# A change to a kernel

A Trainium2 kernel in Tile. Each change is traced through the code before it is run; then its result is given, and at the end why.

## The inputs

From the reference program:

~~~python
D_MODEL = 1024
BATCH = 1
SEQ = 256
DEPTH = 1
DEC_BATCH = 1
DEC_SEQ = 512
PAST_LEN = 128
PLE_DIM = 256
N_ATTN_HEADS = 8
ATTN_HEAD_DIM = 64
ATTN_WIDTH = N_ATTN_HEADS * ATTN_HEAD_DIM
DILATED_PATTERNS = ((128, 1), (512, 4), (2048, 16))
REL_BUCKETS = 32
REL_MAX_DISTANCE = 1024
SSD_HEADS = 8
SSD_HEAD_DIM = 64
SSD_INNER = SSD_HEADS * SSD_HEAD_DIM
SSD_GROUPS = 2
SSD_STATE = 128
SSD_CONV = 5
SSD_CHUNK = 128
CONV_DIM = SSD_INNER + 2 * SSD_GROUPS * SSD_STATE
MIX_WIDTH = ATTN_WIDTH + SSD_INNER
IN_PROJ = 3 * ATTN_WIDTH + SSD_INNER + CONV_DIM + 2 * SSD_HEADS
PROJ_SPLITS = (ATTN_WIDTH, 2 * ATTN_WIDTH, 3 * ATTN_WIDTH, 3 * ATTN_WIDTH + SSD_INNER, 3 * ATTN_WIDTH + SSD_INNER + CONV_DIM)
N_EXPERTS = 16
EXPERT_FF = 2816
CAPACITY_FACTOR = 2
EPS = 1e-6
kernel_name = 'hybrid_dilated_ssd_expert_choice_encoder'
_drawn_inputs = setup_inputs
def setup_inputs(seed: int = 0) -> dict:
    key = jax.random.key(seed)
    ks = jax.random.split(key, 24)
    f32 = jnp.float32
    nrm = lambda k, shape, scale: jax.random.normal(k, shape, f32) * scale
    gain = lambda k, shape: 1.0 + 0.05 * jax.random.normal(k, shape, f32)
    dt0 = jnp.exp(jax.random.uniform(ks[10], (DEPTH, 2, SSD_HEADS), f32, math.log(1e-3), math.log(1e-1)))
    return {
        'x_prompt': nrm(ks[0], (BATCH, SEQ, D_MODEL), 1.0),
        'x_sample': nrm(ks[1], (DEC_BATCH, DEC_SEQ, D_MODEL), 1.0),
        'p_prompt': nrm(ks[2], (DEPTH, BATCH, SEQ, PLE_DIM), 1.0),
        'p_sample': nrm(ks[3], (DEPTH, DEC_BATCH, DEC_SEQ, PLE_DIM), 1.0),
        'rel_bias': nrm(ks[4], (REL_BUCKETS, N_ATTN_HEADS), 0.2),
        'g_mix': gain(ks[5], (DEPTH, D_MODEL)),
        'w_in': nrm(ks[6], (DEPTH, D_MODEL, IN_PROJ), D_MODEL ** -0.5),
        'conv_w': nrm(ks[7], (DEPTH, SSD_CONV, CONV_DIM), SSD_CONV ** -0.5),
        'conv_b': nrm(ks[8], (DEPTH, CONV_DIM), 0.02),
        'dt_bias': dt0 + jnp.log(-jnp.expm1(-dt0)),
        'a_log': jnp.log(jax.random.uniform(ks[9], (DEPTH, 2, SSD_HEADS), f32, 1.0, 16.0)),
        'd_skip': gain(ks[11], (DEPTH, SSD_HEADS)),
        'g_ssd': gain(ks[12], (DEPTH, SSD_INNER)),
        'w_out': nrm(ks[13], (DEPTH, MIX_WIDTH, D_MODEL), MIX_WIDTH ** -0.5),
        'g_ffn': gain(ks[14], (DEPTH, D_MODEL)),
        'w_router': nrm(ks[15], (DEPTH, D_MODEL, N_EXPERTS), D_MODEL ** -0.5),
        'w_gate': nrm(ks[16], (DEPTH, N_EXPERTS, D_MODEL, EXPERT_FF), D_MODEL ** -0.5),
        'w_up': nrm(ks[17], (DEPTH, N_EXPERTS, D_MODEL, EXPERT_FF), D_MODEL ** -0.5),
        'w_down': nrm(ks[18], (DEPTH, N_EXPERTS, EXPERT_FF, D_MODEL), EXPERT_FF ** -0.5),
        'g_pg': gain(ks[19], (DEPTH, D_MODEL)),
        'w_pg': nrm(ks[20], (DEPTH, D_MODEL, D_MODEL), D_MODEL ** -0.5),
        'w_ple': nrm(ks[21], (DEPTH, PLE_DIM, D_MODEL), PLE_DIM ** -0.5),
        'g_ple': gain(ks[22], (DEPTH, D_MODEL)),
        'g_final': gain(ks[23], (D_MODEL,)),
    }
def setup_inputs(seed=0):
    import zlib
    import numpy as np
    out = dict(_drawn_inputs(seed))
    spreads = {}
    factors = {'rel_bias': 3.078, 'd_skip': 2.88, 'g_pg': 7.25, 'g_ple': 2.845, 'conv_b': 3.048}
    for name, (base, spread) in spreads.items():
        noise = np.random.default_rng([zlib.crc32(name.encode()), seed]).standard_normal(out[name].shape)
        drawn = base * np.exp(spread * noise) if base else spread * noise
        out[name] = __import__('jax').numpy.asarray(drawn.astype(out[name].dtype))
    for name, factor in factors.items():
        out[name] = (out[name] * factor).astype(out[name].dtype)
    return out
~~~

## The kernel

This version passes the check below. Parts that the changes do not touch are left out, as marked.

~~~python
import math
from contextlib import ExitStack
import numpy as np
import concourse.bass as bass
import concourse.tile as tile
# ... lines 6 to 11 stand in the diff
AF = mybir.ActivationFunctionType
ALU = mybir.AluOpType
AX = mybir.AxisListType
PSUM = bass.MemoryType.PSUM
DRAM = bass.MemoryType.DRAM
P = 128
D = 1024
KD = D // P
NT = 6
T = NT * P
GROUPS = ((2, 4), (0, 2))
H = 8
HD = 64
W = 512
FF = 2816
NE = 16
NC_E = FF // 256
CAPS = (64, 32)
NS = 96
PLE = 256
# ... lines 32 to 34 left out
class Group:
    def __init__(self, i):
        self.i = i
        self.t0, self.nt = GROUPS[i]
        self.n = self.nt * P
# ... lines 40 to 74 stand in the diff
        while self.n_split < self.n_use + n and self.split():
            pass
# ... lines 77 to 87 stand in the diff
                 g_final, c_masks, c_table, c_rows, y_prompt, y_sample):
    nc, E = tc.nc, mybir.EngineType
    S, Q = Group(0), Group(1)
    def rows(prompt, sample, t):
        return prompt[t * P:(t + 1) * P, :] if t < 2 else sample[(t - 2) * P:(t - 1) * P, :]
    x_rows = lambda t: rows(x_prompt[0], x_sample[0], t)
    p_rows = lambda t: rows(p_prompt[0, 0], p_sample[0, 0], t)
    y_rows = lambda t: rows(y_prompt[0], y_sample[0], t)
    def row_bcast(v, n):
        return bass.AP(tensor=v.tensor, offset=v.offset, ap=[[0, P], [1, n]])
    def pool(name, side):
# ... lines 99 to 125 stand in the diff
    def bank(tag, bufs):
        return psum.tile([P, 512], F32, tag=tag, bufs=bufs, name=tag)
    pA = lambda: bank("pA", 2)
    pB = lambda: bank("pB", 3)
    pT = lambda: bank("pT", 2)
    pO = lambda: bank("pO", 1)
    masks = cpool.tile([P, 6, P], F32, name="masks")
    ident, u_le, u_ge, m_gt, m_lt, ones = (masks[:, i, :] for i in range(6))
    mhalf = cpool.tile([P, 2], F32, name="mhalf")
    rowc = cpool.tile([64, 18], F32, name="rowc")
    feat = cpool.tile([P, 48], F32, name="feat")
    dtb = cpool.tile([P, 2 * H], F32, name="dtb")
    a_neg = cpool.tile([P, 2 * H], F32, name="a_neg")
    dsk = cpool.tile([P, H], F32, name="dsk")
    wr = cpool.tile([P, KD, NE], F32, name="wr")
    gate_s = cpool.tile([NS, NE], F32, name="gate_s")
    idx_i = cpool.tile([NS, NE], I32, name="idx_i")
    tbl = dram.tile([H, 1024], F32, name="tbl")
# ... lines 144 to 150 stand in the diff
        nc.tensor.matmul(out, lhsT=sh, rhs=ml, start=False, stop=False)
        nc.tensor.matmul(out, lhsT=sl, rhs=mh, start=False, stop=last)
    def rstd_of(p, ss, n, width):
        r = p.tile([P, n], F32, tag="rstd", bufs=3, name="rstd")
        nc.vector.tensor_scalar(r, ss, 1.0 / width, EPS, op0=ALU.mult, op1=ALU.add)
        nc.gpsimd.tensor_tensor(r, r, mhalf[:, :n], op=ALU.pow)
        return r
    def sumsq(p, src, scr):
# ... lines 159 to 166 stand in the diff
    def split_to(hi, lo, src):
        nc.scalar.activation(hi, src, AF.Copy)
        nc.vector.tensor_tensor(lo, src, hi, op=ALU.subtract)
    def heads(ap):
        return ap.rearrange("p (h e) -> p h e", e=HD)
    def bc(ap, n):
        return ap.unsqueeze(2).to_broadcast([ap.shape[0], ap.shape[1], n])
    pending, later = [], []
    def flush():
        due = pending + later
        pending.clear()
        later.clear()
        for f in due:
            g = f()
            if g:
                later.append(g)
    def drive(dense, side, per, keep=3):
        due = 0.0
        for unit, evac in dense:
            flush()
            due += per
            while due >= 1.0:
                due -= 1.0
                next(side, None)
            unit()
            pending.append(evac)
            ws.ahead(keep)
    def urgent(gen, offset=2000):
        while True:
            with tc.high_priority(offset=offset):
                if next(gen, gen) is gen:
                    return
            yield
    def chain(*gens):
        for gn in gens:
            yield from gn
    def beside(*gens):
        gens = list(gens)
        while gens:
            for gn in gens[:]:
                if next(gn, gens) is gens:
                    gens.remove(gn)
            yield
# ... lines 210 to 216 left out
        st, tok = {}, slice(0, g.n)
        for u, (m, n) in enumerate(m_list):
            res = {}
            def unit(u=u, m=m, n=n, res=res):
                if u == 0:
                    st["i"], st["w"] = ws.get()
                wh, wl = st["w"]
                res["o"] = o = pA()[:n, :g.n]
                for k in range(KD):
                    mm3(o, (wh[:, k, m:m + n], wl[:, k, m:m + n]), g.hk(k, tok), k == 0, k == KD - 1)
                if u == len(m_list) - 1:
                    ws.free(st["i"])
            yield unit, lambda res=res, m=m: evac(m, res["o"])
    def tok_units(g, evac):
        st = {}
        for t in range(g.nt):
            res = {}
            def unit(t=t, res=res):
                if t == 0:
                    st["i"], st["w"] = ws.get()
                wh, wl = st["w"]
                res["o"] = o = pA()[:, :256]
                for k in range(KD):
                    mm3(o, g.hk(k, slice(t * P, (t + 1) * P)), (wh[:, k, :], wl[:, k, :]), k == 0, k == KD - 1)
                if t == g.nt - 1:
                    ws.free(st["i"])
            yield unit, lambda res=res, t=t: evac(t, res["o"])
    two = [(0, P), (P, P)]
# ... lines 245 to 274 left out
    def units_z(g, func):
        for c in range(2):
            yield from tok_units(g, lambda t, o, c=c: (nc.scalar.activation(
                g.zs[:, t, c * 256:(c + 1) * 256], o, func), None)[1])
    def units_q(g):
        for c in range(2):
            yield from feat_units(g, two, lambda m, o, c=c: (nc.vector.tensor_scalar(
                g.qT[:, 2 * c + m // P, :], o, HD ** -0.5, None, op0=ALU.mult), None)[1])
    def units_k(g):
        for c in range(2):
            yield from feat_units(g, two, lambda m, o, c=c: (nc.scalar.activation(
                g.kT[:, 2 * c + m // P, :], o, AF.Copy), None)[1])
    def units_v(g):
        for c in range(2):
            yield from tok_units(g, lambda t, o, c=c: (nc.scalar.activation(
                g.v[:, t, c * 256:(c + 1) * 256], o, AF.Copy), None)[1])
    def steps_of_dt(g, q2):
        nt = g.nt
# ... lines 293 to 296 left out
        nc.scalar.activation(u, u, AF.Exp, scale=-1.0)
# ... lines 298 to 313 left out
    def ssd(g, q2):
        nt, n = g.nt, g.n
# ... lines 316 to 342 left out
        sums = q2.tile([P, 3, nt, 2 * H], F32, name="sums")
# ... lines 344 to 355 left out
        xm = q2.tile([P, n], F32, tag="ad", bufs=1, name="xmv")[:64]
# ... lines 357 to 370 left out
        rts = {}
# ... lines 372 to 374 left out
                r = q2.tile([64, 4, P], F32R, tag="rt", bufs=4 if nt > 2 else 2, name="rt")
# ... lines 376 to 417 left out
        for j in range(2 * nt + 4):
# ... lines 419 to 474 left out
            if k == 1 and 0 <= tp_ < nt:
# ... lines 476 to 478 left out
                for kk in range(2):
                    nc.scalar.activation(tmp[:, kk * 256:(kk + 1) * 256], y[:, kk * 256:(kk + 1) * 256], AF.Square,
                                         accum_out=ss[:, kk:kk + 1])
                r = rstd_of(q2, ss, 2, 256)
                for kk in range(2):
                    s_ = slice(kk * 256, (kk + 1) * 256)
# ... lines 485 to 487 left out
    def attn(g, q2, look):
        nt, n, depth = g.nt, g.n, 2 * look + 2
# ... lines 490 to 492 left out
        def stack(i, j):
# ... lines 494 to 501 left out
            nc.scalar.activation(k1[own], g.kT[own, i, :], AF.Copy)
            nc.scalar.activation(qs[own], g.qT[own, i, :], AF.Copy)
            nc.gpsimd.tensor_tensor(k2[own], g.kT[own, i, :], k1[own], op=ALU.subtract)
            nc.gpsimd.tensor_tensor(ql[own], g.qT[own, i, :], qs[own], op=ALU.subtract)
# ... lines 506 to 508 left out
            st8[i, j] = qs, k1, k2, s
        for i in range(look):
            for j in range(2):
# ... lines 512 to 518 stand in the diff
            if s < len(slots):
                i, t = slots[s]
                for j in range(2):
                    qs, k1, k2, _ = st8[i, j]
                    p = pB()
                    nc.tensor.matmul(p[:, :n], lhsT=qs[:, t * P:(t + 1) * P], rhs=k1, start=True, stop=False)
                    nc.tensor.matmul(p[:, :n], lhsT=qs[:, t * P:(t + 1) * P], rhs=k2, start=False, stop=True)
                    pl.append(p)
            pp = []
            if 0 <= s - 2 < len(slots):
                for j in range(2):
                    p = pT()
                    for k in range(nt):
                        nc.tensor.transpose(p[:, k * P:(k + 1) * P], lgs[s - 2][j][:, k * P:(k + 1) * P], ident)
                    pp.append(p[:, :n].rearrange("p (j q) -> p j q", j=nt))
            if 0 <= s - 3 < len(slots):
# ... lines 535 to 552 stand in the diff
                    nc.vector.tensor_scalar(st[:, 1:2], st[:, 0:1], -1.0, None, op0=ALU.mult)
                    nc.scalar.activation(lg, lg, AF.Exp, bias=st[:, 1:2], accum_out=st[:, 2:3])
                    lgs[s].append(lg)
                    sts.append(st)
            if pp:
# ... lines 558 to 616 stand in the diff
        for k in range(KD):
# ... lines 618 to 659 stand in the diff
        def load(t):
            pes[t] = pw.tile([P, PLE], F32, tag="pe", bufs=2, name="pe")
# ... lines 662 to 678 stand in the diff
                if c == 0 and t + 1 < NT:
                    turn(t + 1)
# ... lines 681 to 694 stand in the diff
    hqs = pool("hqs", "right")
    qtmp = pool("qtmp", "left")
    tp = pool("setup", "left")
    ht = [hts.tile([P, KD, S.n], F32R, name=f"h{i}") for i in range(2)]
    hq = [hqs.tile([P, KD, Q.n], F32R, name=f"hq{i}") for i in range(2)]
# ... lines 700 to 706 stand in the diff
    Q.zs = qtmp.tile([P, Q.nt, W], F32, name="zsq")
    Q.dtr = qtmp.tile([P, Q.nt, 2 * H], F32, name="dtrq")
    Q.xp = [qtmp.tile([P, Q.n + 4], F32, name=f"xpq{b}") for b in range(2)]
    Q.dtraw = qtmp.tile([16, Q.n], F32, name="dtrawq")
    gm = nrm.tile([P, D], F32, name="gm")
    def load_x(t):
        xt = nrm.tile([P, D], F32, tag="xt", bufs=2, name="xt")
        nc.sync.dma_start(xt, x_rows(t))
        return xt
    def norm_x(xt):
        norm(xt, gm, nrm.tile([P, D], F32, tag="scr", bufs=1, name="scr"))
    mview = c_masks.rearrange("p (m s) -> p m s", m=6)
    xq = [load_x(Q.t0)]
# ... lines 720 to 727 stand in the diff
    nc.scalar.activation(warm, mhalf, AF.Square)
    def setup():
        fr = tp.tile([48, P], F32, name="fr")
        gf = tp.tile([KD, P], F32, name="gf")
# ... lines 732 to 736 left out
        nc.sync.dma_start(dtb, row_bcast(dt_bias[0].rearrange("a h -> (a h)"), 2 * H))
# ... lines 738 to 756 left out
        for c0, n in ((0, 512), (512, 511)):
# ... lines 758 to 766 left out
    def norm_s():
        for t in range(S.nt):
            xt = load_x(S.t0 + t)
# ... lines 770 to 775 left out
    prep = setup()
    next(prep)
    for t in range(2):
        norm_x(xq[t])
        turn_in(Q, t, xq[t], 0)
        turn_in(Q, t, xq[t], 4)
    ws.ahead(1)
    next(prep)
    drive(units_xbc(Q, False), beside(prep, steps_of_dt(Q, qtmp)), 1)
    tp.release()
    x_s = norm_s()
    drive(units_z(Q, AF.Silu), beside(skews(), x_s), 2)
# ... lines 788 to 794 stand in the diff
    flush()
    p2.release()
    qtmp.release()
    hqs.release()
    nrm.release()
# ... lines 800 to 805 stand in the diff
    S.dtr = sbc.tile([P, S.nt, 2 * H], F32, name="dtr")
    S.xp = [xps.tile([P, S.n + 4], F32, name=f"xp{b}") for b in range(2)]
    S.dtraw = xps.tile([16, S.n], F32, name="dtraw")
    p2 = pool("attq", "right")
# ... lines 810 to 816 stand in the diff
    flush()
    for j in range(4):
        for t_ in (S.xsT, S.bcT):
            nc.scalar.activation(t_[:, j], t_[:, j], AF.Silu)
    p2.release()
    xps.release()
    qkvq.release()
    sst = pool("ssdt", "left")
# ... lines 825 to 831 stand in the diff
        flush()
    flush()
    sst.release()
# ... lines 835 to 1017 stand in the diff
    l, s = i[:, None], i[None, :]
    m = np.stack([l == s, l <= s, l >= s, l > s, l < s, np.ones((P, P), bool)], axis=1)
    return np.ascontiguousarray(m.reshape(P, 6 * P).astype(np.float32))
def _rows():
# ... lines 1022 to 1024 left out
    return np.ascontiguousarray(np.concatenate([var[:, None], 1.0 - var[:, None], sel], axis=1))
# ... lines 1026 to 1041 left out
def kernel(**inputs):
# ... lines 1043 to 1048 left out
    for name, a in given:
        arrays[f"in_{name}"] = a
        args.append(nc.dram_tensor(f"in_{name}", a.shape, mybir.dt.from_np(a.dtype), kind="ExternalInput").ap())
    for i, (shape, dtype) in enumerate(_OUTS):
        args.append(nc.dram_tensor(f"out_{i}", shape, mybir.dt.from_np(np.dtype(dtype)), kind="ExternalOutput").ap())
# ... lines 1054 to 1057 left out
~~~

## The check

Each version is built for the chip and then run in the instruction-level simulator with its race detector on. The run must end, and the outputs must be finite and agree with the reference within bounds. A version can fail by a data race, a semaphore race, a deadlock, NaN or inf, wrong values, a read of memory that it has not written, or a refusal by the build. The simulator fills memory that was never written with NaN and refuses most reads of bytes that still belong to an earlier tile. Tile gives a tile its slot at its first write; tiles of one tag take their slots in the order in which the code first writes them, while other ready work may be reordered; a deadlock over slots is found when the kernel is built.

## Change 1, to the kernel above

~~~diff
--- before.py
+++ after.py
@@ -6,6 +6,7 @@
 from concourse import mybir
 from concourse._compat import with_exitstack
 F32 = mybir.dt.float32
+BF16 = mybir.dt.bfloat16
 F32R = mybir.dt.float32r
 I32 = mybir.dt.int32
 U32 = mybir.dt.uint32
@@ -40,35 +41,47 @@
 class Stream:
     def __init__(self, nc, items):
         self.nc, self.items = nc, items
-        self.raw_free, self.hl_free, self.raw, self.hl = [], [], {}, {}
+        self.free_raw, self.free_pairs, self.raw, self.hl = [], [], {}, {}
         self.n_dma = self.n_split = self.n_use = 0
-    def add_raw(self, pool, tags):
-        self.raw_free += [(pool, t) for t in tags]
+        self.retired, self.joining = None, (None, [])
+    def add(self, pool, n_raw, n_pairs=0):
+        self.free_raw += [(pool, f"r{i}") for i in range(n_raw)]
+        self.free_pairs += [((pool, f"h{i}"), (pool, f"l{i}")) for i in range(n_pairs)]
         self.pump()
-    def add_hl(self, pool, tags):
-        self.hl_free += [(pool, t) for t in tags]
+    def join(self, pool):
+        self.joining = pool, []
+    def retire(self, pool):
+        self.free_raw = [s for s in self.free_raw if s[0] is not pool]
+        self.retired = pool
+    def tile(self, slot, i, dtype):
+        k, n = self.items[i][1:]
+        t = slot[0].tile([P, 2048], dtype, tag=slot[1], bufs=1, name="ws")
+        return t[:, :k * n].rearrange("p (k n) -> p k n", k=k)
     def pump(self):
-        while self.raw_free and self.n_dma < len(self.items):
-            pool, tag = self.raw_free.pop(0)
-            src, k, n = self.items[self.n_dma]
-            r = pool.tile([P, 2048], F32, tag=tag, bufs=1, name="raw")
-            r = r[:, :k * n].rearrange("p (k n) -> p k n", k=k)
-            self.nc.sync.dma_start(r, src)
-            self.raw[self.n_dma] = r, (pool, tag)
+        while self.free_raw and self.n_dma < len(self.items):
+            s = self.free_raw.pop(0)
+            t = self.tile(s, self.n_dma, F32)
+            self.nc.sync.dma_start(t, self.items[self.n_dma][0])
+            self.raw[self.n_dma] = t, s
             self.n_dma += 1
     def split(self):
-        if self.n_split >= self.n_dma or not self.hl_free:
+        i = self.n_split
+        if i >= self.n_dma or not self.free_pairs:
             return False
-        r, slot = self.raw.pop(self.n_split)
-        k, n = r.shape[1], r.shape[2]
-        pool, tag = self.hl_free.pop(0)
-        hi, lo = (pool.tile([P, 2048], F32R, tag=tag + x, bufs=1, name="w" + x)[:, :k * n].rearrange(
-            "p (k n) -> p k n", k=k) for x in "hl")
-        self.nc.scalar.activation(hi, r, AF.Copy)
-        self.nc.vector.tensor_tensor(lo, r, hi, op=ALU.subtract)
-        self.hl[self.n_split] = (hi, lo), (pool, tag)
+        pair = self.free_pairs.pop(0)
+        hi, lo = (self.tile(s, i, F32R) for s in pair)
+        raw, s = self.raw.pop(i)
+        self.nc.scalar.activation(hi, raw, AF.Copy)
+        self.nc.vector.tensor_tensor(lo, raw, hi, op=ALU.subtract)
+        self.hl[i] = (hi, lo), pair
         self.n_split += 1
-        self.raw_free.append(slot)
+        if s[0] is self.joining[0]:
+            self.joining[1].append(s)
+            if len(self.joining[1]) == 2:
+                self.free_pairs.append(tuple(self.joining[1]))
+                self.joining = None, []
+        elif s[0] is not self.retired:
+            self.free_raw.append(s)
         self.pump()
         return True
     def ahead(self, n):
@@ -77,11 +90,11 @@
     def get(self):
         while self.n_split <= self.n_use:
             if not self.split():
-                raise ValueError("no buffer for the next weights")
+                raise ValueError("no slot for the next weights")
         self.n_use += 1
         return self.n_use - 1, self.hl[self.n_use - 1][0]
     def free(self, i):
-        self.hl_free.append(self.hl.pop(i)[1])
+        self.free_pairs.append(self.hl.pop(i)[1])
 @with_exitstack
 def block_kernel(ctx, tc, x_prompt, x_sample, p_prompt, p_sample, rel_bias, g_mix, w_in, conv_w, conv_b, dt_bias,
                  a_log, d_skip, g_ssd, w_out, g_ffn, w_router, w_gate, w_up, w_down, g_pg, w_pg, w_ple, g_ple,
@@ -99,27 +112,33 @@
         return tc.alloc_tile_pool(name=name, bufs=1, side=side, reuse_waits="tile")
     def cols(w, c0, n):
         return w[:, c0:c0 + n].rearrange("(k p) c -> p k c", p=P), w.shape[0] // P, n
+    def halves(w, c0, n):
+        k = 2048 // n
+        return [cols(w[r:r + k * P, :], c0, n) for r in range(0, w.shape[0], k * P)]
     proj_xbc = [cols(w_in[0], 2048 + 256 * c, 256) for c in range(4)]
     proj_xbc.insert(1, cols(w_in[0], 3072, 16))
     proj_z = [cols(w_in[0], 1536 + 256 * c, 256) for c in range(2)]
     proj_q, proj_k, proj_v = ([cols(w_in[0], 512 * j + 256 * c, 256) for c in range(2)] for j in range(3))
-    proj_o = [cols(w_out[0], 256 * c, 256) for c in range(4)]
-    items = 2 * (proj_xbc + proj_z + proj_v + proj_q + proj_k) + 2 * proj_o
-    items.append((w_ple[0].rearrange("(k p) c -> p k c", p=P), 2, D))
-    steps = [(e, c) for e in range(NE) for c in range(NC_E)]
-    DLAG = 2
-    for i in range(len(steps) + DLAG):
+    proj_o = [cols(w_out[0][r:r + 512, :], 512 * c, 512) for r in (512, 0) for c in range(2)]
+    items = 2 * (proj_xbc + proj_z + proj_v + proj_q + proj_k) + proj_o
+    cuts = [(f, min(512, FF - f)) for f in range(0, FF, 512)]
+    steps = [(e, f, n) for e in range(NE) for f, n in cuts]
+    PLE_AT = 44
+    for i in range(len(steps) + 1):
+        if i == PLE_AT:
+            items.append((w_ple[0].rearrange("(k p) c -> p k c", p=P), 2, D))
         if i < len(steps):
-            e, c = steps[i]
-            items += [cols(w_gate[0, e], 256 * c, 256), cols(w_up[0, e], 256 * c, 256)]
-        if i >= DLAG:
-            e, c = steps[i - DLAG]
-            items.append((w_down[0, e, 256 * c:256 * (c + 1), :].rearrange("(j p) d -> p j d", p=P), 2, D))
-    items += [cols(w_pg[0], 256 * c, 256) for c in range(4)]
+            e, f, n = steps[i]
+            items += halves(w_gate[0, e], f, n) + halves(w_up[0, e], f, n)
+        if i >= 1:
+            e, f, n = steps[i - 1]
+            items += [(w_down[0, e, r:r + 256, :].rearrange("(j p) d -> p j d", p=P), 2, D)
+                      for r in range(f, f + n, 256)]
+    items += halves(w_pg[0], 0, 512) + halves(w_pg[0], 512, 512)
     ws = Stream(nc, items)
     cpool = pool("consts", "left")
-    raw_a = pool("raw_a", "left")
-    hl_1 = pool("hl_1", "left")
+    w_a = pool("w_a", "left")
+    mxa = pool("mxa", "left")
     mxs = pool("mxs", "left")
     dram = ctx.enter_context(tc.tile_pool(name="dram", bufs=1, space=DRAM))
     psum = ctx.enter_context(tc.tile_pool(name="psum", bufs=1, space=PSUM))
@@ -144,7 +163,6 @@
     tbl_rep = dram.tile([H, P, 1024], F32, name="tbl_rep")
     hn_d = dram.tile([T, D], F32, name="hn_d")
     acc_d = dram.tile([T, D], F32, name="acc_d")
-    e_d = dram.tile([T, D], F32, name="e_d")
     def mm3(out, st, mv, first, last):
         (sh, sl), (mh, ml) = st, mv
         nc.tensor.matmul(out, lhsT=sh, rhs=mh, start=first, stop=False)
@@ -159,8 +177,8 @@
         ss = p.tile([P, 1], F32, tag="ss", bufs=3, name="ss")
         nc.scalar.activation(scr, src, AF.Square, accum_out=ss)
         return ss
-    def transposes(src, k0, k, n=P):
-        p = pT()
+    def transposes(src, k0, k, n=P, bank=None):
+        p = (bank or pT)()
         for j in range(k):
             nc.tensor.transpose(p[:, j * n:(j + 1) * n], src[:, (k0 + j) * P:(k0 + j + 1) * P], ident[:n, :n])
         return p[:, :k * n].rearrange("p (j q) -> p j q", j=k)
@@ -512,7 +530,7 @@
                 stack(i, j)
                 yield
         slots = [(i, t) for i in range(4) for t in range(nt)]
-        lgs, pts = {}, {}
+        lgs, pts, st_of = {}, {}, {}
         po = None
         for s in range(len(slots) + 3):
             pl = []
@@ -535,18 +553,17 @@
                 ia, ta = slots[s - 3]
                 if ta == 0:
                     po = pO()
-                for k in range(nt):
-                    for j in range(2):
-                        h = 2 * ia + j
-                        nc.tensor.matmul(po[j * HD:(j + 1) * HD, ta * P:(ta + 1) * P],
-                                         lhsT=g.v[:, k, h * HD:(h + 1) * HD], rhs=pts[s - 3][j][:, k, :],
-                                         start=k == 0, stop=k == nt - 1, skip_group_check=True)
+                for j in range(2):
+                    h, c = 2 * ia + j, ta * P + j * HD
+                    for k in range(nt):
+                        nc.tensor.matmul(po[:, c:c + HD], lhsT=pts[s - 3][j][:, k, :],
+                                         rhs=g.v[:, k, h * HD:(h + 1) * HD], start=k == 0, stop=k == nt - 1)
             sts = []
             if pl:
                 lgs[s] = []
                 for j in range(2):
                     lg = g.lg[s % 3][:, j, :]
-                    st = q2.tile([P, 4], F32, tag="st", bufs=4, name="st")
+                    st = q2.tile([P, 4], F32, tag="st", bufs=10, name="st")
                     u0 = 384 - P * t - u_0
                     nc.vector.tensor_tensor_reduce(lg, pl[j][:, :n], st8[i, j][3][:, u0:u0 + n], 1.0, NEG,
                                                    op0=ALU.add, op1=ALU.max, accum_out=st[:, 0:1])
@@ -558,59 +575,60 @@
                 pts[s - 2] = [g.pt[:, 2 * (s % 2) + j].rearrange("p (k q) -> p k q", k=nt) for j in range(2)]
                 nc.scalar.activation(pts[s - 2][0], pp[0], AF.Copy)
                 nc.vector.tensor_copy(pts[s - 2][1], pp[1])
-            for j, st in enumerate(sts):
-                nc.vector.reciprocal(st[:, 3:4], st[:, 2:3])
-                nc.vector.tensor_scalar(lgs[s][j], lgs[s][j], st[:, 3:4], None, op0=ALU.mult)
-            if 0 <= s - 3 < len(slots) and ta == nt - 1:
-                nc.scalar.activation(g.qT[:, ia, :], po[:, :n], AF.Copy)
+            st_of[s] = sts
+            if 0 <= s - 3 < len(slots):
+                for j, st in enumerate(st_of[s - 3]):
+                    h, c = 2 * ia + j, ta * P + j * HD
+                    nc.vector.reciprocal(st[:, 3:4], st[:, 2:3])
+                    nc.vector.tensor_scalar(g.om[ta][:, h * HD:(h + 1) * HD], po[:, c:c + HD], st[:, 3:4], None,
+                                            op0=ALU.mult)
             if s < len(slots) and i + look < 4 and t < 2:
                 stack(i + look, t)
             yield
-    def units_out(g, order, last):
+    def units_out(part, order, mp):
         wo, tiles = {}, {}
-        def prep(t):
-            tok = slice(t * P, (t + 1) * P)
-            mh = wk.tile([P, KD, P], F32R, tag="mh", bufs=2, name="mh")
-            ml = wk.tile([P, KD, P], F32R, tag="ml", bufs=2, name="ml")
-            for k0, src in ((4, g.xsT[:, :, tok]), (0, g.qT[:, :, tok])):
-                split_to(mh[:, k0:k0 + 4, :], ml[:, k0:k0 + 4, :], src)
-            xm = wk.tile([P, D], F32, tag="xm", bufs=2, name="xm")
-            nc.sync.dma_start(xm, x_rows(g.t0 + t))
-            tiles[t] = mh, ml, xm
-        prep(0)
-        for t, c in order:
-            if t not in tiles:
-                prep(t)
-            mh, ml, xm = tiles[t]
+        def prep(g, t):
+            if (g.i, t) not in tiles:
+                src = g.xsT[:, :, t * P:(t + 1) * P] if part else transposes(g.om[t], 0, 4)
+                tiles[g.i, t] = [mp.tile([P, 4, P], F32R, tag="m" + x, bufs=2, name="m" + x) for x in "hl"]
+                split_to(*tiles[g.i, t], src)
+        prep(*order[0][:2])
+        for u, (g, t, c) in enumerate(order):
             res = {}
-            def unit(t=t, c=c, mh=mh, ml=ml, res=res):
+            def unit(g=g, t=t, c=c, u=u, res=res):
+                prep(g, t)
                 if c not in wo:
                     wo[c] = ws.get()
+                mh, ml = tiles[g.i, t]
                 wh, wl = wo[c][1]
                 res["p"] = p = pA()
-                for k in range(KD):
-                    mm3(p[:, :256], (mh[:, k, :], ml[:, k, :]), (wh[:, k, :], wl[:, k, :]), k == 0, k == KD - 1)
-                if t == last:
+                for k in range(4):
+                    mm3(p, (mh[:, k, :], ml[:, k, :]), (wh[:, k, :], wl[:, k, :]), k == 0, k == 3)
+                if all(x[2] != c for x in order[u + 1:]):
                     ws.free(wo[c][0])
-            def evac(c=c, xm=xm, res=res):
-                s_ = slice(c * 256, (c + 1) * 256)
-                with tc.high_priority(offset=200):
-                    nc.vector.tensor_tensor(xm[:, s_], xm[:, s_], res["p"][:, :256], op=ALU.add)
+                for x in order[u + 1:u + 3]:
+                    if (x[0].i, x[1]) not in tiles:
+                        prep(*x[:2])
+                        break
+            def evac(g=g, t=t, c=c, u=u, res=res):
+                s_ = slice(c * 512, (c + 1) * 512)
+                xm = g.xm[t]
+                nc.vector.tensor_tensor(xm[:, s_], xm[:, s_], res["p"], op=ALU.add)
+                if part == 0 and all(x[:2] != (g, t) for x in order[u + 1:]):
+                    to_route.append(router(g, t, xm))
             yield unit, evac
-            if c == 2 and t + 1 < g.nt and t + 1 not in tiles:
-                prep(t + 1)
-            if c == 3:
-                g.rt.append(router(g, wk, t, xm))
-    def router(g, wk, t, xm):
+    to_route, route_act = [], []
+    def router(g, t, xm):
         row = slice((g.t0 + t) * P, (g.t0 + t + 1) * P)
-        hn = wk.tile([P, D], F32, tag="hn", bufs=1, name="hn")
+        hn = fin.tile([P, D], F32, tag="hn", bufs=2, name="hn")
         r = rstd_of(wk, sumsq(wk, xm, hn), 1, D)
-        xT = wk.tile([P, KD, P], F32, tag="xT", bufs=1, name="xT")
+        xT = fin.tile([P, KD, P], F32, tag="xT", bufs=2, name="xT")
         nc.sync.dma_start(acc_d[row, :], xm)
         for k0 in (0, 4):
             src = transposes(xm, k0, 4)
             nc.scalar.activation(xT[:, k0:k0 + 4, :], src, AF.Copy)
-        nc.vector.scalar_tensor_tensor(hn, xm, r, g.gff, op0=ALU.mult, op1=ALU.mult)
+        nc.gpsimd.tensor_tensor(hn, xm, gff, op=ALU.mult)
+        nc.scalar.activation(hn, hn, AF.Copy, scale=r)
         nc.sync.dma_start(hn_d[row, :], hn)
         yield
         pr = pB()
@@ -618,42 +636,36 @@
             nc.tensor.matmul(pr[:, :NE], lhsT=xT[:, k, :], rhs=wr[:, k, :], start=k == 0, stop=k == KD - 1)
         st = wk.tile([P, 4], F32, tag="st3", bufs=2, name="st3")
         af = wk.tile([P, NE], F32, tag="af", bufs=2, name="af")
-        nc.vector.tensor_scalar(af, pr[:, :NE], r, None, op0=ALU.mult)
-        nc.vector.tensor_reduce(st[:, 0:1], af, axis=AX.X, op=ALU.max)
-        nc.vector.tensor_scalar(st[:, 1:2], st[:, 0:1], -1.0, None, op0=ALU.mult)
-        g.last_act = nc.scalar.activation(af, af, AF.Exp, bias=st[:, 1:2], accum_out=st[:, 2:3])
+        nc.vector.tensor_reduce(st[:, 0:1], pr[:, :NE], axis=AX.X, op=ALU.max)
+        nc.vector.tensor_scalar(st[:, 1:2], st[:, 0:1], r, -1.0, op0=ALU.mult, op1=ALU.mult)
+        route_act.append(nc.scalar.activation(af, pr[:, :NE], AF.Exp, bias=st[:, 1:2], scale=r, accum_out=st[:, 2:3]))
         nc.vector.reciprocal(st[:, 3:4], st[:, 2:3])
         nc.vector.tensor_scalar(af, af, st[:, 3:4], None, op0=ALU.mult)
         yield
-        p = pO() if g is S else pT()
+        p = pO()
         nc.tensor.transpose(p[:NE, :P], af, ident)
-        g.last_dve = nc.vector.tensor_copy(g.aff[:, t * P:(t + 1) * P], p[:NE, :P])
-        yield
-    def routers(g):
+        nc.vector.tensor_copy(affs[0][g.row:g.row + NE, t * P:(t + 1) * P], p[:NE, :P])
+        g.routed += 1
+        yield
+    def routers():
         while True:
-            if g.rt:
-                cur = g.rt.pop(0)
-                yield from cur
+            if to_route:
+                yield from to_route.pop(0)
             else:
                 yield
-    def top_k(g):
-        cap = CAPS[g.i]
-        s0 = sum(CAPS[:g.i])
-        for r8 in range(s0, s0 + cap, 8):
-            s_ = slice(r8, r8 + 8)
-            nc.vector.max(vals[:, s_], g.aff)
-            nc.vector.max_index(idx_u[:, s_], vals[:, s_], g.aff)
-            if r8 + 8 < s0 + cap:
-                nc.vector.match_replace(g.aff, vals[:, s_], g.aff, -1.0)
-            yield
-        s_ = slice(s0, s0 + cap)
-        g.last_dve = nc.vector.tensor_copy(idx_f[:, s_], idx_u[:, s_])
-        if g.t0:
-            nc.vector.tensor_scalar(idx_f[:, s_], idx_f[:, s_], float(g.t0 * P), None, op0=ALU.add)
-        yield
+    def after(g, gen):
+        while g.routed < g.nt:
+            yield
+        yield from gen
+    def top_k(r):
+        n = NE if r < FIRST_Q else 32 + NE
+        s_, a, b = slice(8 * r, 8 * r + 8), affs[r % 2][:n], affs[(r + 1) % 2][:n]
+        nc.vector.max(vals[:n, s_], a)
+        if r < ROUNDS - 1:
+            nc.vector.match_replace(b, vals[:n, s_], a, -1.0)
+        nc.vector.max_index(idx_u[:n, s_], vals[:n, s_], a)
     def ple():
-        pw = pool("ple", "right")
-        gpl = pw.tile([P, D], F32, name="gpl")
+        gpl = xms.tile([P, D], F32, tag="x5", bufs=1, name="gpl")
         nc.sync.dma_start(gpl, row_bcast(g_ple[0], D))
         wi, wp = ws.get()
         pes, pts = {}, {}
@@ -662,17 +674,17 @@
             nc.sync.dma_start(pes[t], p_rows(t))
         def turn(t):
             peh, pel = (pw.tile([P, 2, P], F32R, tag="pe" + x, bufs=2, name="pe" + x) for x in "hl")
-            split_to(peh, pel, transposes(pes[t], 0, 2))
+            split_to(peh, pel, transposes(pes[t], 0, 2, bank=pO))
             pts[t] = peh, pel
         load(0)
         load(1)
         turn(0)
         yield
         for t in range(NT):
-            ev = pw.tile([P, D], F32, tag="ev", bufs=4, name="ev")
+            evs[t] = ev = pw.tile([P, D], F32, tag=f"ev{t}", bufs=1, name="ev")
             for c in range(2):
                 s_ = slice(c * 512, (c + 1) * 512)
-                p = pB()
+                p = pO()
                 for k in range(2):
                     mm3(p, (pts[t][0][:, k, :], pts[t][1][:, k, :]), (wp[0][:, k, s_], wp[1][:, k, s_]), k == 0, k == 1)
                 nc.scalar.activation(ev[:, s_], p, AF.Copy)
@@ -681,14 +693,14 @@
                     if t + 2 < NT:
                         load(t + 2)
                 yield
-            scr = wk.tile([P, D], F32, tag="hn", bufs=1, name="scr")
+            scr = pw.tile([P, D], BF16, tag="scr", bufs=1, name="scr")
             r = rstd_of(wk, sumsq(wk, ev, scr), 1, D)
-            nc.vector.scalar_tensor_tensor(ev, ev, r, gpl, op0=ALU.mult, op1=ALU.mult)
-            nc.sync.dma_start(e_d[t * P:(t + 1) * P, :], ev)
+            nc.gpsimd.tensor_tensor(ev, ev, gpl, op=ALU.mult)
+            nc.scalar.activation(ev, ev, AF.Copy, scale=r)
         ws.free(wi)
-        pw.release()
-    S.qT, S.xsT = (mxs.tile([P, 4, S.n], F32, name=x) for x in ("qT", "xsT"))
-    Q.qT, Q.xsT = (mxs.tile([P, 4, Q.n], F32, name=x) for x in ("qTq", "xsTq"))
+    for g, x in ((S, ""), (Q, "q")):
+        g.xsT = mxs.tile([P, 4, g.n], F32, name="xsT" + x)
+    Q.om = [mxa.tile([P, W], F32, name=f"omq{t}") for t in range(Q.nt)]
     hts = pool("hts", "right")
     qkvq = pool("qkvq", "right")
     nrm = pool("norms", "right")
@@ -700,7 +712,8 @@
     for g, h in ((S, ht), (Q, hq)):
         g.hk = lambda k, tok, h=h: (h[0][:, k, tok], h[1][:, k, tok])
         g.hT = lambda k0, tok, h=h: (h[0][:, k0:k0 + 4, tok], h[1][:, k0:k0 + 4, tok])
-        g.dt_known, g.rt = False, []
+        g.dt_known, g.routed = False, 0
+    Q.qT = qkvq.tile([P, 4, Q.n], F32, name="qTq")
     Q.kT = qkvq.tile([P, 4, Q.n], F32, name="kTq")
     Q.v = qkvq.tile([P, Q.nt, W], F32, name="vq")
     Q.bcT = qtmp.tile([P, 4, Q.n], F32, name="bcTq")
@@ -720,8 +733,7 @@
     nc.sync.dma_start(ident, mview[:, 0, :])
     nc.gpsimd.dma_start(gm, row_bcast(g_mix[0], D))
     xq.append(load_x(Q.t0 + 1))
-    ws.add_raw(raw_a, ["raw0", "raw1"])
-    ws.add_hl(hl_1, ["a", "b"])
+    ws.add(w_a, 2, 2)
     nc.sync.dma_start(masks[:, 1:, :], mview[:, 1:, :])
     nc.vector.memset(mhalf, -0.5)
     warm = tp.tile([P, 2], F32, name="warm")
@@ -788,7 +800,7 @@
     p2 = pool("ssdq", "left")
     Q.xs = p2.tile([P, Q.nt, W], F32, name="xsq")
     side = beside(ssd(Q, p2), x_s)
-    drive(chain(units_v(Q), units_q(Q), units_k(Q)), side, 1.25)
+    drive(chain(units_v(Q), units_q(Q), units_k(Q)), side, 1.4)
     for _ in side:
         flush()
     flush()
@@ -800,6 +812,7 @@
     skv = pool("skv", "left")
     sbc = pool("sbc", "left")
     xps = pool("xps", "right")
+    S.qT = skv.tile([P, 4, S.n], F32, name="qT")
     S.kT = skv.tile([P, 4, S.n], F32, name="kT")
     S.v = skv.tile([P, S.nt, W], F32, name="v")
     S.bcT = sbc.tile([P, 4, S.n], F32, name="bcT")
@@ -810,7 +823,7 @@
     Q.lg = [p2.tile([P, 2, Q.n], F32, name=f"lgq{i}") for i in range(3)]
     Q.pt = p2.tile([P, 4, Q.n], F32, name="ptq")
     side = beside(attn(Q, p2, 2), steps_of_dt(S, sbc))
-    drive(units_xbc(S, True), side, 1.5)
+    drive(units_xbc(S, True), side, 1.25)
     for _ in side:
         flush()
     flush()
@@ -825,7 +838,7 @@
     S.zs = sst.tile([P, S.nt, W], F32, name="zs")
     S.xs = sst.tile([P, S.nt, W], F32, name="xs")
     side = ssd(S, sst)
-    drive(units_z(S, AF.Silu), side, 1.125)
+    drive(units_z(S, AF.Silu), side, 0.8)
     drive(units_v(S), side, 1.125)
     drive(chain(units_q(S), units_k(S)), side, 1)
     for _ in side:
@@ -835,183 +848,201 @@
     sbc.release()
     hts.release()
     wk = pool("work", "right")
-    Q.aff, S.aff = (wk.tile([NE, g.n], F32, name="aff") for g in (Q, S))
-    vals = wk.tile([NE, NS], F32, name="vals")
-    idx_u = wk.tile([NE, NS], U32, name="idxu")
-    idx_f = wk.tile([NE, NS], F32, name="idxf")
-    S.gff = Q.gff = wk.tile([P, D], F32, tag="g0", bufs=1, name="gff")
-    nc.sync.dma_start(S.gff, row_bcast(g_ffn[0], D))
+    ROUNDS = CAPS[S.i] // 8
+    FIRST_Q = ROUNDS - CAPS[Q.i] // 8
+    S.row, Q.row = 0, 32
+    affs = [wk.tile([32 + NE, S.n], F32, name=f"aff{i}") for i in range(2)]
+    vals = wk.tile([32 + NE, CAPS[S.i]], F32, name="vals")
+    idx_u = wk.tile([32 + NE, CAPS[S.i]], U32, name="idxu")
+    idx_f = wk.tile([32 + NE, CAPS[S.i]], F32, name="idxf")
+    for a in affs:
+        nc.gpsimd.memset(a, -1.0)
+    xms = pool("xms", "right")
+    for g in (S, Q):
+        g.xm = [xms.tile([P, D], F32, tag=f"x{g.t0 + t}", bufs=1, name="xm") for t in range(g.nt)]
+        for t in range(g.nt):
+            nc.sync.dma_start(g.xm[t], x_rows(g.t0 + t))
+    oms = pool("oms", "right")
+    S.om = [oms.tile([P, W], F32, tag=f"o{t}", bufs=1, name="om") for t in range(S.nt)]
     at = pool("atts", "right")
     S.lg = [at.tile([P, 2, S.n], F32, name=f"lg{i}") for i in range(3)]
     S.pt = at.tile([P, 4, S.n], F32, name="pt")
-    def choices_q():
-        rq = routers(Q)
-        while len(Q.rt) < 2:
-            yield
-        for _ in range(6):
-            next(rq)
-            yield
-        yield from top_k(Q)
-    mix, chq = attn(S, at, 1), choices_q()
-    drive(units_out(Q, [(t, c) for c in range(4) for t in range(2)], 1), beside(mix, chq), 2.4)
+    mix = attn(S, at, 1)
+    every = [(g, t) for g in (S, Q) for t in range(g.nt)]
+    drive(units_out(4, [(g, t, c) for g, t in every for c in range(2)], at), mix, 1.5)
     for _ in mix:
         flush()
-        next(chq, None)
+    flush()
     flush()
     at.release()
     skv.release()
-    hl_2 = pool("hl_2", "right")
-    ws.add_hl(hl_2, ["c", "d"])
-    raw_b = pool("raw_b", "right")
-    ws.add_raw(raw_b, [f"rb{i}" for i in range(4)])
-    rts = routers(S)
-    drive(units_out(S, [(t, c) for t in range(4) for c in range(4)], 3), beside(rts, chq), 1, 4)
-    for _ in chq:
-        pass
     mxs.release()
-    ew = pool("expert", "left")
-    raw_c = pool("raw_c", "left")
-    ws.add_raw(raw_c, [f"rc{i}" for i in range(2)])
-    xw, py, hvs, hts_, wds = {}, {}, {}, {}, {}
+    fin = pool("fin", "left")
+    gff = fin.tile([P, D], F32, name="gff")
+    nc.sync.dma_start(gff, row_bcast(g_ffn[0], D))
+    w_b = pool("w_b", "right")
+    ws.add(w_b, 3, 1)
+    w_d = pool("w_d", "right")
+    ws.add(w_d, 4)
+    rts = routers()
+    order = [(g, t, c) for pr in (((S, 0), (S, 1)), ((S, 2),), ((S, 3),), ((Q, 0),), ((Q, 1),)) for c in range(2) for g, t in pr]
+    units = units_out(0, order, fin)
+    drive((next(units) for _ in range(8)), rts, 1.5, 2)
+    flush()
+    while S.routed < S.nt:
+        next(rts)
+    for r in range(FIRST_Q):
+        top_k(r)
+    drive(units, rts, 2, 0)
+    flush()
+    xw, py, hvs, hts_, evs = {}, {}, {}, {}, {}
     def gather(e):
-        xg = wk.tile([NS, D], F32, tag="xm", bufs=2, name="xg")
+        xg = xms.tile([NS, D], F32, tag=f"x{e % 2}", bufs=1, name="xg")
         nc.gpsimd.indirect_dma_start(out=xg, out_offset=None, in_=hn_d,
                                      in_offset=bass.IndirectOffsetOnAxis(ap=idx_i[:, e:e + 1], axis=0))
         xw[e] = xg
     def turn_x(e):
         xg = xw[e]
-        xh, xl = (wk.tile([P, KD, P], F32R, tag=t, bufs=2, name="xe") for t in ("mh", "ml"))
+        xh, xl = (xep.tile([P, KD, P], F32R, tag="x" + t, bufs=2, name="xe") for t in "hl")
         for k0 in (0, 4):
             src = transposes(xg, k0, 4, NS)
             split_to(xh[:, k0:k0 + 4, :NS], xl[:, k0:k0 + 4, :NS], src)
         xw[e] = xh, xl
-    emb = ple()
-    next(emb)
-    flush()
-    for _ in urgent(chain((next(rts) for _ in range(4)), top_k(S))):
-        next(emb, None)
-    for _ in emb:
-        pass
-    with tc.issue_after(S.last_act.ins):
-        ws.ahead(1)
-    with tc.high_priority(offset=2000):
-        p = pO()
-        nc.tensor.transpose(p[:NS, :NE], idx_f, ident[:NE, :NE])
-        nc.tensor.transpose(p[:NS, NE:2 * NE], vals, ident[:NE, :NE])
-        i_dve = nc.vector.tensor_copy(idx_i, p[:NS, :NE])
-        i_act = nc.scalar.activation(gate_s, p[:NS, NE:2 * NE], AF.Copy)
-        gather(0)
-        turn_x(0)
-    with tc.issue_after(i_dve.ins), tc.issue_after(i_act.ins):
-        ws.ahead(3)
-    def gate_up(i):
-        e, c = steps[i]
+    while Q.routed < Q.nt:
+        next(rts)
+    fin.release()
+    mxa.release()
+    xep = pool("xep", "left")
+    w_c = pool("w_c", "left")
+    ws.add(w_c, 3)
+    for r in range(FIRST_Q, ROUNDS):
+        top_k(r)
+    sq, tq = slice(32, 32 + NE), slice(8 * FIRST_Q, 8 * ROUNDS)
+    nc.vector.tensor_scalar(idx_f[:NE], idx_u[:NE], float(S.t0 * P), None, op0=ALU.add)
+    nc.vector.tensor_copy(idx_f[sq, tq], idx_u[sq, tq])
+    p, p_q = pO(), pB()
+    for u, (x, y) in enumerate(((idx_f, idx_i), (vals, gate_s))):
+        cs, cq = slice(32 * u, 32 * u + NE), slice(32 * u + 16, 32 * u + 16 + NE)
+        nc.tensor.transpose(p[:64, cs], x[:NE], ident[:NE, :NE])
+        nc.tensor.transpose(p_q[:32, cq], x[sq, tq], ident[sq, sq])
+        i_dve = nc.vector.tensor_copy(y[:64], p[:64, cs])
+        i_dve = nc.vector.tensor_copy(y[64:], p_q[:32, cq])
+    gather(0)
+    turn_x(0)
+    with tc.issue_after(i_dve.ins):
+        ws.ahead(2)
+    def up_proj(i):
+        e, f, n = steps[i]
         xh, xl = xw[e]
-        p = pA()
-        for j in range(2):
+        p = pA()[:NS, :n]
+        kc = 2048 // n
+        for k0 in range(0, KD, kc):
             wi, (wh, wl) = ws.get()
-            for k in range(KD):
-                mm3(p[:NS, j * 256:(j + 1) * 256], (xh[:, k, :NS], xl[:, k, :NS]), (wh[:, k, :], wl[:, k, :]),
-                    k == 0, k == KD - 1)
+            for k in range(kc):
+                mm3(p, (xh[:, k0 + k, :NS], xl[:, k0 + k, :NS]), (wh[:, k, :], wl[:, k, :]),
+                    k0 + k == 0, k0 + k == KD - 1)
             ws.free(wi)
             ws.ahead(3)
-        sg = ew.tile([NS, 256], F32, tag="sg", bufs=1, name="sg")
-        hv = ew.tile([NS, 256], F32, tag="hv", bufs=2, name="hv")
-        return p, sg, hv
+        return p
+    def turn_h(i):
+        n = steps[i][2]
+        j = n // P
+        hth, htl = (oms.tile([P, 4, NS], F32R, tag=x, bufs=1, name="ht")[:, :j] for x in ("o3", "o4"))
+        split_to(hth, htl, transposes(hvs.pop(i), 0, j, NS))
+        hts_[i] = hth, htl
     def down(i):
-        e, c = steps[i]
-        if c == 0:
+        e, f, n = steps[i]
+        if f == 0:
             py[e] = [pB(), pB()]
-        wi, (wh, wl) = ws.get()
         hh, hl = hts_.pop(i)
-        for j in range(2):
-            kt = 2 * c + j
-            for n in range(2):
-                cs = slice(512 * n, 512 * n + 512)
-                mm3(py[e][n][:NS, :], (hh[:, j, :], hl[:, j, :]), (wh[:, j, cs], wl[:, j, cs]),
-                    kt == 0, kt == 2 * NC_E - 1)
-        ws.free(wi)
-        ws.ahead(3)
+        for r in range(n // 256):
+            wi, (wh, wl) = ws.get()
+            for j in range(2):
+                for c in range(2):
+                    cs = slice(512 * c, 512 * c + 512)
+                    mm3(py[e][c][:NS, :], (hh[:, 2 * r + j, :], hl[:, 2 * r + j, :]), (wh[:, j, cs], wl[:, j, cs]),
+                        f + r + j == 0, f + n == FF and 2 * r + j == n // P - 1)
+            ws.free(wi)
+            ws.ahead(3)
     def emit(e):
-        ye = wk.tile([NS, D], F32, tag="hn", bufs=1, name="ye")
+        ye = xms.tile([NS, D], F32, tag="x2", bufs=1, name="ye")
         for n in range(2):
             nc.scalar.activation(ye[:, n * 512:(n + 1) * 512], py[e][n][:NS, :], AF.Copy, scale=gate_s[:, e:e + 1])
         nc.gpsimd.indirect_dma_start(out=acc_d, out_offset=bass.IndirectOffsetOnAxis(ap=idx_i[:, e:e + 1], axis=0),
                                      in_=ye, in_offset=None, compute_op=ALU.add)
-    raw_d = pool("raw_d", "left")
-    ws.add_raw(raw_d, [f"rd{i}" for i in range(3)])
-    gpg, gfi = (wk.tile([P, D], F32, tag=x, bufs=1, name=x) for x in ("g0", "xT"))
+    gpg, gfi = (xms.tile([P, D], F32, tag=f"x{i}", bufs=1, name="g") for i in (3, 4))
     nc.sync.dma_start(gpg, row_bcast(g_pg[0], D))
     nc.sync.dma_start(gfi, row_bcast(g_final, D))
     ws.ahead(3)
-    n_steps = len(steps)
-    for i in range(n_steps + DLAG):
-        if i < n_steps:
-            e, c = steps[i]
-            if c == 3 and e + 1 < NE:
+    emb = None
+    for i in range(len(steps) + 1):
+        if i == 8:
+            ws.join(w_b)
+        if i == PLE_AT - 4:
+            ws.retire(w_d)
+        if i == PLE_AT:
+            w_d.release()
+            pw = pool("ple", "right")
+            emb = ple()
+        if emb:
+            next(emb, None)
+        if i < len(steps):
+            e, f, n = steps[i]
+            if e + 1 < NE and f == 512:
                 gather(e + 1)
-            if c == 8 and e + 1 < NE:
+            if e + 1 < NE and f == 1536:
                 turn_x(e + 1)
-            p, sg, hv = gate_up(i)
-        if 0 <= i - 1 < n_steps:
-            hv1 = hvs.pop(i - 1)
-            src = transposes(hv1, 0, 2, NS)
-        if i < n_steps:
-            nc.scalar.activation(sg, p[:NS, :256], AF.Silu)
-            nc.vector.tensor_tensor(hv, sg, p[:NS, 256:], op=ALU.mult)
-            hvs[i] = hv
-        if 0 <= i - 1 < n_steps:
-            hth = ew.tile([P, 2, NS], F32R, tag="hth", bufs=2, name="hth")
-            htl = ew.tile([P, 2, NS], F32R, tag="htl", bufs=2, name="htl")
-            split_to(hth, htl, src)
-            hts_[i - 1] = hth, htl
-        if i >= DLAG:
-            down(i - DLAG)
-            if steps[i - DLAG][1] == NC_E - 1:
-                emit(steps[i - DLAG][0])
+            pg = up_proj(i)
+            sg = oms.tile([NS, 512], F32, tag="o0", bufs=1, name="sg")[:, :n]
+            hvs[i] = oms.tile([NS, 512], F32, tag=f"o{1 + i % 2}", bufs=1, name="hv")[:, :n]
+            nc.scalar.activation(sg, pg, AF.Silu)
+        if i >= 1:
+            turn_h(i - 1)
+        if i < len(steps):
+            pu = up_proj(i)
+            nc.vector.tensor_tensor(hvs[i], sg, pu, op=ALU.mult)
+        if i >= 1:
+            down(i - 1)
+            if steps[i - 1][1] + steps[i - 1][2] == FF:
+                emit(steps[i - 1][0])
     wg = [ws.get() for _ in range(4)]
-    raw_d.release()
-    raw_c.release()
-    ew.release()
-    raw_b.release()
+    w_c.release()
     q5 = pool("ph5", "right")
     xs5 = {}
     def tail_prep(t):
         tok = slice(t * P, (t + 1) * P)
-        xt = q5.tile([P, D], F32, tag="xt5", bufs=4, name="xt5")
-        et = q5.tile([P, D], F32, tag="et5", bufs=3, name="et5")
+        xt = xms.tile([P, D], F32, tag=f"x{(0, 1, 2, 5)[t % 4]}", bufs=1, name="xt5")
         nc.sync.dma_start(xt, acc_d[tok, :])
-        nc.sync.dma_start(et, e_d[tok, :])
         xg = q5.tile([P, D], F32, tag="xg5", bufs=2, name="xg5")
         nc.vector.tensor_tensor(xg, xt, gpg, op=ALU.mult)
-        xh, xl = (wk.tile([P, KD, P], F32R, tag=g_, bufs=2, name="x5") for g_ in ("mh", "ml"))
+        xh, xl = (xep.tile([P, KD, P], F32R, tag="x" + t_, bufs=2, name="x5") for t_ in "hl")
         for k0 in (0, 4):
             split_to(xh[:, k0:k0 + 4, :], xl[:, k0:k0 + 4, :], transposes(xg, k0, 4))
-        r = rstd_of(wk, sumsq(wk, xt, q5.tile([P, D], F32, tag="scr5", bufs=2, name="scr5")), 1, D)
-        xs5[t] = xt, et, xh, xl, r
+        r = rstd_of(wk, sumsq(wk, xt, q5.tile([P, D], BF16, tag="scr5", bufs=2, name="scr5")), 1, D)
+        xs5[t] = xt, evs[t], xh, xl, r
     tail_prep(0)
     for t in range(NT):
         if t + 1 < NT:
             tail_prep(t + 1)
         xt, et, xh, xl, r = xs5.pop(t)
         sg = q5.tile([P, D], F32, tag="sg5", bufs=2, name="sg5")
-        for c in range(4):
-            s_ = slice(c * 256, (c + 1) * 256)
+        for c in range(2):
+            s_ = slice(c * 512, (c + 1) * 512)
             p = pA()
-            wh, wl = wg[c][1]
             for k in range(KD):
-                mm3(p[:, :256], (xh[:, k, :], xl[:, k, :]), (wh[:, k, :], wl[:, k, :]), k == 0, k == KD - 1)
-            nc.scalar.activation(sg[:, s_], p[:, :256], AF.Sigmoid, scale=r)
+                wh, wl = wg[2 * c + k // 4][1]
+                mm3(p, (xh[:, k, :], xl[:, k, :]), (wh[:, k % 4, :], wl[:, k % 4, :]), k == 0, k == KD - 1)
+            nc.scalar.activation(sg[:, s_], p, AF.Sigmoid, scale=r)
             nc.vector.tensor_tensor(sg[:, s_], sg[:, s_], et[:, s_], op=ALU.mult)
             nc.vector.tensor_tensor(sg[:, s_], sg[:, s_], xt[:, s_], op=ALU.add)
-        r = rstd_of(wk, sumsq(wk, sg, q5.tile([P, D], F32, tag="scr5", bufs=2, name="scr5")), 1, D)
+        r = rstd_of(wk, sumsq(wk, sg, q5.tile([P, D], BF16, tag="scr5", bufs=2, name="scr5")), 1, D)
         for h in range(2):
             s_ = slice(h * 512, (h + 1) * 512)
             nc.vector.scalar_tensor_tensor(sg[:, s_], sg[:, s_], r, gfi[:, s_], op0=ALU.mult, op1=ALU.mult)
             nc.sync.dma_start(y_rows(t)[:, s_], sg[:, s_])
-    for p in (q5, hl_2, wk):
+    for p in (q5, pw, w_b, oms, xms, wk):
         p.release()
-    for p in (hl_1, raw_a, cpool):
+    for p in (xep, w_a, cpool):
         p.release()
 def _masks():
     i = np.arange(P)
~~~

### Trace

1. Diff in order.
 - `BF16` is added as a dtype name.
 - `Stream` is rewritten: raw tags `r{i}`, pair tags `h{i}`/`l{i}`, plus `join` and `retire`.
 - Items: `proj_o` becomes 512×512 pieces, expert weights use 512-wide cuts, and the `w_ple` item sits at step 44.
 - Pools `w_a` and `mxa` are new and `e_d` is dropped. `transposes` takes a bank.
 - `attn`: PV output is token-major into `po[:, c:c+HD]`, normalised into `g.om`; `st` has 10 bufs.
 - `units_out` has two parts; `router` and `top_k` share `affs`; `ple` moves into the expert loop on `pO`.
 - `qT` moves to `qkvq`/`skv`. Drive rates change.
 - Pools `xms`, `oms`, `fin`, `w_b`, `w_d`, `xep` and `w_c` appear, and `pw` is now opened in the expert loop. The expert loop runs one step behind, and the tail uses `evs` and four weight pairs.

2. Do the items match the gets? `proj_o` rows 512 come first, then rows 0; `units_out(4, ...)` reads `xsT` (formerly k 4..7) and `units_out(0, ...)` reads `om`. FF = 2816 gives five cuts of 512 and one of 256, so there are 96 steps. `halves` with n=512 gives k=4 and two items; n=256 gives k=8 and one item. `up_proj` has `kc = 2048 // n`, the same 4 or 8. Step i consumes gate(i), up(i), down(i-1), as listed. At i=44 `emb = ple()` and `next(emb)` fetch `w_ple` before gate 44, where `PLE_AT` put it. The final four pieces are read as `wg[2 * c + k // 4]`. The orders agree.

3. Can `get` run out of slots? Pairs: 2 in `w_a`, so `wo[0]` and `wo[1]` of part 4 hold both until units 11 and 12. Part 0 starts with 3 pairs, two held, and the third may hold the first gate piece. Both are freed at the last two units. `ws.join(w_b)` at i=8 turns two of three `w_b` raws into the fourth pair. `ple` holds one for 14 calls (steps 44 to 57), leaving three. The tail holds exactly four. The raw count ends at 2+1+3 = 6 after the retirement, so `n_split >= n_dma` is never stuck.

4. Is a `w_d` tile alive at `w_d.release()`? Retirement is at i=40, at most ten raws are outstanding, and steps 40..43 consume over twenty items in order. `elif s[0] is not self.retired` stops reissue. All four are read before the release. A joined slot becomes F32R only after its two raw readers are already in the code.

5. Attention. `lhsT=pts[..][:, k, :]` is [key, query] and `rhs=g.v[:, k, 64 cols]` is [key, 64]; the output is [query, 64] as `om` needs. The last c for nt=4 is 3*128+64 = 448, ending at 512: one bank. Does `start` for j=1 damage j=0? The Trainium skill's PSUM page says the first-matmul flag clears bits over the bank, not data; group j=0 has already stopped, as have earlier `ta` columns. DVE reads of `po` alternate with PE writes of the same bank, an order the framework keeps. Exponentials are now transposed unnormalised; the factor per query is applied at s with `st_of[s - 3]`. Live `st` tiles: steps s-3..s, two each, 8 against 10. `lg` at s uses slot s%3 while the transposes read (s-2)%3; these differ. Correct algebra.

6. `mh`/`ml` with two bufs. Part 0 order begins S0,S1,S0,S1,S2,S2,S3,S3. u=0 prepares S1; u=2 prepares S2 after the matmuls of S0's last unit were emitted; u=4 prepares S3 after u=3, S1's last. Part 4: u=2 prepares S2 after S0 ended at u=1. No new first write precedes an old reader.

7. Do the router loops terminate? After eight units and `flush()`, all four S evacuations have appended routers, so `S.routed` reaches 4; the Q loop likewise reaches 2. `gff` and `fin` exist before any router runs. `Exp(scale=r, bias=-r*max)` equals the former exponent.

8. `top_k`. ROUNDS=8, FIRST_Q=4. Rounds 0..3 touch rows :16 and alternate buffers; round 3 writes `affs[0][:16]`. Q's affinities land in `affs[0]` rows 32:48. Round 4 reads `affs[0][:48]`, and b is rewritten over 48 rows. Are rows 16:32 and Q's columns 256+ defined? The memset of -1.0 wrote them. Q's 256 probabilities exceed -1, so 32 valid distinct indices come out. `max_index` reads a, which is not altered by a replace into b.

9. Index transposes. `idx_f[sq, tq]` is [16, 32] at partition 32 with `ident[sq, sq]` at partition 32; output on partitions 0:32 of `p_q`. Row tile 0 writes go to `p`, row tile 32 writes to `p_q`: different banks, which the skill's TensorE tiling warning requires. Copies go to `y[:64]` and `y[64:]`, start 64 with 32 rows: a quadrant start. Unwritten `idx_f[sq, :32]` is never read. S gets +256, Q +0, so scatter indices are unique within an expert.

10. Reused tags. xm: Q x0,x1 and S x2..x5. Later xg uses x0/x1, ye x2, gpg x3, gfi x4, gpl x5; all routers are done. xg(e+1) replaces xg(e-1), already turned. Tail x0,x1,x2,x5: t=4 retakes x0 after t=0 finished; gpl ended near step 57. `oms`: sg o0, hv o1/o2, ht o3/o4; hv(i) takes the slot read by `turn_h(i-2)` in step i-1. `py` holds two of three pB banks and nothing else in the loop takes pB; `ple` uses pO, each tile evacuated before the next. Down flags: `f + r + j == 0` only at the first k tile; stop only at FF's last.

11. Pool stacks. Left: consts, w_a, mxa, (mxs, skv gone), fin; then xep, w_c. Right: wk, xms, oms, at; then w_b, w_d→pw, q5. Every release is of the top.

12. Space in the expert loop, in bytes: consts about 4192 (printed tiles), w_a 49152, xep 16384, w_c 24576, wk about 5248, xms 24576, oms 9728, w_b 40960, w_d 32768. Sum 207584 against about 208 KiB (about 212,800), leaving about 5,200. `pw`: pe 2048, peh+pel 4096, ev 24576, scr 2048 = 32768, exactly w_d's. The tail drops 24576 and adds q5's 20480. The attention phase grows by some KiB, and its stack tiles stand in left-out lines, so that total cannot be formed.

13. Operands. GpSimd ops on `hn`, `ev`: SBUF only. `hvs` multiply has one PSUM input. BF16 `scr` receives only discarded squares; the sum goes to F32 `ss`. `tensor_scalar` on uint32 into F32 is computed in fp32, exact below 2^24. Legal on the printed rules.

14. Rates. S `units_z` slows to 0.8, attention beside `units_xbc` to 1.25: consumers come later, which is safe. Q's 1.4 runs `ssd(Q)` after z and xbc are complete, and the remaining side work is drained afterwards.

15. Weighing: no fault was followed to a failure. The riskiest new access is the reuse of `w_d`'s bytes by `pw`, closed by `ws.retire(w_d)` four steps earlier. Residual risk is space in the attention phase and a builder check on the BF16 scratch. The forecast is a pass.

Verdict before the run: it passes the check (chance of passing: 82 in 100).

### Result

The version passed the check.

## Why change 1 passed

A near version failed with a data race:

~~~text
PsumBankConflict: PSUM bank conflict (core 0): PE WRITE(pO_4804) and the earlier PE WRITE(pO_4804) both use PSUM bank 7, partitions 0-31, and nothing orders them: the earlier instruction is PE instruction #2529 and engine PE is only synchronized with PE instructions through #2528. PSUM collision: two Tensor Engine matmuls from different row tiles (stationary operands at SBUF partitions 0 and 32, tiling mode 32x128) write the same PSUM bank quadrant (partitions 0-63 and 0-31) without ordering. The PE array runs different row tiles of one tiling mode concurrently; on trn2 this is NRT error 1004 (PSUM_COLLISION) at 4 or more fp32 columns per matmul and silently wrong sums at 1-2 columns.
[cut]
~~~

From that version to this one:

~~~diff
--- before.py
+++ after.py
@@ -921,11 +921,11 @@
     nc.vector.tensor_scalar(idx_f[:NE], idx_u[:NE], float(S.t0 * P), None, op0=ALU.add)
     nc.vector.tensor_copy(idx_f[sq, tq], idx_u[sq, tq])
-    p = pO()
+    p, p_q = pO(), pB()
     for u, (x, y) in enumerate(((idx_f, idx_i), (vals, gate_s))):
         cs, cq = slice(32 * u, 32 * u + NE), slice(32 * u + 16, 32 * u + 16 + NE)
         nc.tensor.transpose(p[:64, cs], x[:NE], ident[:NE, :NE])
-        nc.tensor.transpose(p[:32, cq], x[sq, tq], ident[sq, sq])
+        nc.tensor.transpose(p_q[:32, cq], x[sq, tq], ident[sq, sq])
         i_dve = nc.vector.tensor_copy(y[:64], p[:64, cs])
-        i_dve = nc.vector.tensor_copy(y[64:], p[:32, cq])
+        i_dve = nc.vector.tensor_copy(y[64:], p_q[:32, cq])
     gather(0)
     turn_x(0)
~~~

The place most easily broken is the pair of index and value transposes after the last `top_k` round. `S.row, Q.row = 0, 32` puts Q's results on partitions 32 to 47, so `x[:NE]` enters TensorE at row tile 0 and `x[sq, tq]` at row tile 32. Their outputs cover PSUM partitions 0-63 and 0-31, which share a quadrant.

The near version wrote both into one `pO()` tile: `p[:64, cs]` and `p[:32, cq]`. Disjoint columns did not help. Its message names row tiles at partitions 0 and 32, the quadrant ranges 0-63 and 0-31, and bank 7. The only differing lines are these transposes, their copies and the allocation, so the tie is firm.

`p, p_q = pO(), pB()` gives the second row tile its own bank; `p` receives only row tile 0 and `p_q` only row tile 32. The deciding rule stands in the message and on the Trainium skill's PSUM page: different row tiles must not write one bank's quadrant at once, and in-order issue on TensorE does not prevent it. `py` cannot be disturbed, since it takes its `pB` banks later.

The simulator's pass says nothing by itself about the chip; this version was not run there.

The trace in hindsight. The forecast was right. Step 9 decided it: it named the two row tiles, put them in `p` and `p_q`, and closed the risk by the separate banks, which is the very fault of the near version. The slot counts, the 96 steps and the sum of 207584 bytes over the printed tiles come out the same on recount, the small tiles padded to 32 bytes. Step 12 left the attention phase's space open because of left-out lines, and step 15 left open a builder check on the BF16 scratch; the pass settles both for the build and the simulator. Step 3's "may hold the first gate piece" was a guess that nothing rested on.

To carry over. When a change packs small transposes or matmuls of one tiling mode whose stationary operands start at different 32-partition rows, and nothing orders them, check that outputs of different row tiles that share a PSUM quadrant go to PSUM tiles of their own; separate columns of one bank quadrant are not enough.
